# Page pool used for the split activations in the paired loads of the output and down projections

A Trainium2 kernel in Tile, reviewed for correctness before it was run.

## The reference

~~~python
import jax, jax.numpy as jnp
from jax import lax
import numpy as np
D_MODEL = 1024
BATCH = 1
SEQ = 2048
DEPTH = 1
LRU_HEADS = 16
LRU_HEAD_DIM = 64
D_LRU = LRU_HEADS * LRU_HEAD_DIM
SC_GROUPS = 8
SC_GROUP_DIM = 64
D_SC = SC_GROUPS * SC_GROUP_DIM
D_MIX = D_LRU + D_SC
D_IN = 2 * D_LRU + 3 * D_SC
LRU_CONV_WIDTH = 4
SC_CONV_WIDTH = 3
RG_C = 8.0
D_FF = 3 * D_MODEL
FFN_CONV_WIDTH = 3
EPS = 1e-6
kernel_name = "hymba_style_rglru_shortconv_convffn"
def rms_norm(x, g):
    xf = x.astype(jnp.float32)
    y = xf * lax.rsqrt(jnp.mean(xf * xf, axis=-1, keepdims=True) + EPS)
    return (y * g.astype(jnp.float32)).astype(x.dtype)
def causal_dwconv(x, w):
    k_width = w.shape[0]
    s = x.shape[1]
    xp = jnp.pad(x, ((0, 0), (k_width - 1, 0), (0, 0)))
    y = xp[:, 0:s] * w[0]
    for k in range(1, k_width):
        y = y + xp[:, k:k + s] * w[k]
    return y
def rg_lru(x, wa, ba, wx, bx, lam):
    bsz, s, c = x.shape
    xh = x.reshape(bsz, s, LRU_HEADS, LRU_HEAD_DIM)
    r = jax.nn.sigmoid(jnp.einsum('bshi,hij->bshj', xh, wa).reshape(bsz, s, c) + ba)
    i = jax.nn.sigmoid(jnp.einsum('bshi,hij->bshj', xh, wx).reshape(bsz, s, c) + bx)
    log_a = -RG_C * r.astype(jnp.float32) * jax.nn.softplus(-lam.astype(jnp.float32))
    a = jnp.exp(log_a)
    mult = jnp.sqrt(-jnp.expm1(2.0 * log_a))
    b = mult * (i * x).astype(jnp.float32)
    def combine(left, right):
        a1, b1 = left
        a2, b2 = right
        return a1 * a2, a2 * b1 + b2
    _, h = lax.associative_scan(combine, (a, b), axis=1)
    return h.astype(x.dtype)
def setup_inputs(seed: int = 0) -> dict:
    key = jax.random.key(seed)
    ks = jax.random.split(key, 20)
    f32 = jnp.float32
    res_scale = (2.0 * DEPTH) ** -0.5
    x = jax.random.normal(ks[0], (BATCH, SEQ, D_MODEL), f32)
    norm1_g = 1.0 + 0.02 * jax.random.normal(ks[1], (DEPTH, D_MODEL), f32)
    w_in = jax.random.normal(ks[2], (DEPTH, D_MODEL, D_IN), f32) * D_MODEL ** -0.5
    lru_conv_w = jax.random.normal(ks[3], (DEPTH, LRU_CONV_WIDTH, D_LRU), f32) * LRU_CONV_WIDTH ** -0.5
    lru_conv_b = 0.02 * jax.random.normal(ks[4], (DEPTH, D_LRU), f32)
    lru_wa = jax.random.normal(ks[5], (DEPTH, LRU_HEADS, LRU_HEAD_DIM, LRU_HEAD_DIM), f32) * LRU_HEAD_DIM ** -0.5
    lru_ba = 0.02 * jax.random.normal(ks[6], (DEPTH, D_LRU), f32)
    lru_wx = jax.random.normal(ks[7], (DEPTH, LRU_HEADS, LRU_HEAD_DIM, LRU_HEAD_DIM), f32) * LRU_HEAD_DIM ** -0.5
    lru_bx = 0.02 * jax.random.normal(ks[8], (DEPTH, D_LRU), f32)
    u = jax.random.uniform(ks[9], (DEPTH, D_LRU), f32, minval=0.9, maxval=0.999)
    a0 = u ** (1.0 / RG_C)
    lru_lambda = jnp.log(a0) - jnp.log1p(-a0)
    sc_conv_w = jax.random.normal(ks[10], (DEPTH, SC_CONV_WIDTH, D_SC), f32) * SC_CONV_WIDTH ** -0.5
    w_out = jax.random.normal(ks[11], (DEPTH, D_MIX, D_MODEL), f32) * D_MIX ** -0.5 * res_scale
    norm2_g = 1.0 + 0.02 * jax.random.normal(ks[12], (DEPTH, D_MODEL), f32)
    w_up = jax.random.normal(ks[13], (DEPTH, D_MODEL, 2 * D_FF), f32) * D_MODEL ** -0.5
    ffn_conv_w = jax.random.normal(ks[14], (DEPTH, FFN_CONV_WIDTH, 2 * D_FF), f32) * FFN_CONV_WIDTH ** -0.5
    w_down = jax.random.normal(ks[15], (DEPTH, D_FF, D_MODEL), f32) * D_FF ** -0.5 * res_scale
    final_g = 1.0 + 0.02 * jax.random.normal(ks[16], (D_MODEL,), f32)
    return {"x": x, "norm1_g": norm1_g, "w_in": w_in, "lru_conv_w": lru_conv_w,
            "lru_conv_b": lru_conv_b, "lru_wa": lru_wa, "lru_ba": lru_ba, "lru_wx": lru_wx,
            "lru_bx": lru_bx, "lru_lambda": lru_lambda, "sc_conv_w": sc_conv_w, "w_out": w_out,
            "norm2_g": norm2_g, "w_up": w_up, "ffn_conv_w": ffn_conv_w, "w_down": w_down,
            "final_g": final_g}
def reference(x, norm1_g, w_in, lru_conv_w, lru_conv_b, lru_wa, lru_ba, lru_wx, lru_bx,
              lru_lambda, sc_conv_w, w_out, norm2_g, w_up, ffn_conv_w, w_down, final_g):
    splits = [D_LRU, 2 * D_LRU, 2 * D_LRU + D_SC, 2 * D_LRU + 2 * D_SC]
    for l in range(DEPTH):
        h = rms_norm(x, norm1_g[l])
        z = jnp.einsum('bsd,de->bse', h, w_in[l])
        lru_x, lru_gate, sc_b, sc_c, sc_x = jnp.split(z, splits, axis=-1)
        lru_x = causal_dwconv(lru_x, lru_conv_w[l]) + lru_conv_b[l]
        y_lru = rg_lru(lru_x, lru_wa[l], lru_ba[l], lru_wx[l], lru_bx[l], lru_lambda[l]) \
            * jax.nn.gelu(lru_gate)
        y_sc = sc_b * causal_dwconv(sc_c * sc_x, sc_conv_w[l])
        y_mix = jnp.concatenate([y_lru, y_sc], axis=-1)
        x = x + jnp.einsum('bse,ed->bsd', y_mix, w_out[l])
        h = rms_norm(x, norm2_g[l])
        u = causal_dwconv(jnp.einsum('bsd,df->bsf', h, w_up[l]), ffn_conv_w[l])
        gate, up = jnp.split(u, 2, axis=-1)
        x = x + jnp.einsum('bsf,fd->bsd', jax.nn.gelu(gate) * up, w_down[l])
    return rms_norm(x, final_g)
_drawn_inputs = setup_inputs
def setup_inputs(seed=0):
    import zlib
    import numpy as np
    out = dict(_drawn_inputs(seed))
    spreads = {}
    factors = {'norm1_g': 3.493,
     'lru_ba': 55.859,
     'lru_bx': 57.883,
     'norm2_g': 17.363,
     'final_g': 8.176,
     'lru_conv_b': 5.713}
    for name, (base, spread) in spreads.items():
        noise = np.random.default_rng([zlib.crc32(name.encode()), seed]).standard_normal(out[name].shape)
        drawn = base * np.exp(spread * noise) if base else spread * noise
        out[name] = __import__('jax').numpy.asarray(drawn.astype(out[name].dtype))
    for name, factor in factors.items():
        out[name] = (out[name] * factor).astype(out[name].dtype)
    return out
~~~

## The kernel before

This version deadlocked:

~~~text
DeadlockException: Deadlock detected!
Tile wh_d1_1_23_16205 (needed by I-16210, InstActivation from kernel.py::135) is waiting for a slot of tag 'w' of pool 'sb' (bufs=10); all of that tag's slots are held by wh_d1_1_20_16172, wh_d1_1_21_16179, wh_d1_1_22_16198, wl_d1_1_20_16173, wl_d1_1_21_16180, wl_d1_1_22_16199, yb_d1_1_20_16174, yb_d1_1_21_16181, yb_d1_1_22_16200, yb_d1_1_23_16207.
If the tiles on a line above must be live at the same time, raise bufs= for their tag or give some of them another tag.
  line 714, in kernel: with tile.TileContext(nc) as tc:
~~~

~~~python
from contextlib import ExitStack
import concourse.bass as bass
import concourse.tile as tile
from concourse import mybir
from concourse._compat import with_exitstack
F32 = mybir.dt.float32
F32R = mybir.dt.float32r
AF = mybir.ActivationFunctionType
ALU = mybir.AluOpType
P = 128
D = 1024
S = 2048
KC = D // P
T = 1024
NB = 512
NH = S // T
NLRU = 8
NSC = 4
NFF = 24
UNITS = [(u[0], int(u[1])) for u in "L0 L1 S0 L2 L3 S1 L4 L5 S2 L6 L7 S3".split()]
EPS = 1e-6
HP = 120
HW = 90
WARM = 11
NOUT = NLRU + NSC
LASTK = 4
O_G1, O_G2, O_GF = 0, 8, 16
O_LCW = 24
O_LCB = O_LCW + 32
O_BA = O_LCB + 8
O_BX = O_BA + 8
O_LAM = O_BX + 8
O_SCW = O_LAM + 8
O_FCW = O_SCW + 12
NPAR = O_FCW + 144
@with_exitstack
def block_kernel(
    ctx: ExitStack,
    tc: tile.TileContext,
    xT: bass.AP,
    w_in: bass.AP,
    w_gate: bass.AP,
    w_out: bass.AP,
    w_up: bass.AP,
    w_down: bass.AP,
    par: bass.AP,
    yT: bass.AP,
):
    nc = tc.nc
    ctx.enter_context(tc.manual_schedule(engines={mybir.EngineType.PE, mybir.EngineType.SP}))
    cp = ctx.enter_context(tc.tile_pool(name="cp", bufs=1))
    sb = ctx.enter_context(tc.tile_pool(name="sb", bufs=1))
    ub = ctx.enter_context(tc.tile_pool(name="ub", bufs=1))
    dr = ctx.enter_context(tc.tile_pool(name="dr", bufs=1, space=bass.MemoryType.DRAM))
    pp = ctx.enter_context(tc.tile_pool(name="pp", bufs=8, space=bass.MemoryType.PSUM))
    prm = cp.tile([P, NPAR], F32, name="prm")
    nc.sync.dma_start(prm, par)
    ones = cp.tile([P, P], F32, name="ones")
    nc.gpsimd.memset(ones, 1.0 / D)
    ones_r = cp.tile([P, P], F32R, name="ones_r")
    nc.scalar.activation(ones_r, ones, AF.Copy)
    eps = cp.tile([P, 1], F32, name="eps")
    nc.gpsimd.memset(eps, EPS)
    c8 = cp.tile([P, NLRU], F32, name="c8")
    nc8 = cp.tile([P, NLRU], F32, name="nc8")
    xl_halo = cp.tile([P, NLRU, 3], F32, name="xl_halo")
    h_last = cp.tile([P, NLRU], F32, name="h_last")
    p_halo = cp.tile([P, NSC, 2], F32, name="p_halo")
    u_halo = cp.tile([P, 2 * NFF, 2], F32, name="u_halo")
    y_d = [[dr.tile([P, T], F32, name=f"y_d{h}_{k}") for k in range(NOUT)] for h in range(NH)]
    f_d = [[dr.tile([P, T], F32, name=f"f_d{h}_{k}") for k in range(NFF)] for h in range(NH)]
    x2_d = [[dr.tile([2, P, T], F32, name=f"x2_d{h}_{m}") for m in range(KC // 2)] for h in range(NH)]
    x3_d = [dr.tile([2, P, T], F32, name=f"x3_d{m}") for m in range(KC // 2)]
    def col(o):
        return prm[:, o : o + 1]
    def page(name, tag, bufs):
        return sb.tile([P, 2, NB], F32, name=name, tag=tag, bufs=bufs)
    def act(name):
        return page(name, "act", 28)
    def wpage(name):
        return page(name, "w", 10)
    def tmp(name):
        return page(name, "tmp", 6)
    def big(name):
        return ub.tile([P, T + 3], F32, name=name, tag="u", bufs=4)
    def raw_tile(name):
        return sb.tile([P, 6, NB], F32, name=name, tag="wr", bufs=2)
    def pst(name):
        return pp.tile([P, NB], F32, name=name, tag="ps")
    def pst2(name):
        return [pst(f"{name}_b{b}") for b in range(T // NB)]
    def flat(t):
        return t.rearrange("p a b -> p (a b)")
    def r32(ap):
        return ap.bitcast(F32R)
    def blk(b):
        return slice(b * NB, (b + 1) * NB)
    def decay_rates():
        z = cp.tile([P, NLRU], F32, name="dz")
        t = cp.tile([P, NLRU], F32, name="dt")
        e = cp.tile([P, NLRU], F32, name="de")
        s2 = cp.tile([P, NLRU], F32, name="ds2")
        lam = prm[:, O_LAM : O_LAM + NLRU]
        nc.vector.tensor_scalar(z, lam, -1.0, None, ALU.mult)
        nc.vector.tensor_tensor(z, z, lam, ALU.max)
        nc.scalar.activation(t, z, AF.Tanh, scale=1.0 / 16.0)
        nc.vector.tensor_scalar(e, t, 1.0, None, ALU.add)
        nc.vector.reciprocal(e, e)
        nc.vector.tensor_scalar(t, t, -1.0, 1.0, ALU.mult, ALU.add)
        nc.vector.tensor_tensor(e, e, t, ALU.mult)
        for _ in range(3):
            nc.vector.tensor_tensor(e, e, e, ALU.mult)
        nc.vector.tensor_scalar(t, e, 2.0, None, ALU.add)
        nc.vector.reciprocal(t, t)
        nc.vector.tensor_tensor(t, t, e, ALU.mult)
        nc.vector.tensor_tensor(s2, t, t, ALU.mult)
        nc.vector.tensor_scalar(e, s2, 1.0 / 21.0, None, ALU.mult)
        for k in range(9, 0, -1):
            nc.vector.scalar_tensor_tensor(e, e, 1.0 / (2 * k + 1), s2, ALU.add, ALU.mult)
        nc.vector.scalar_tensor_tensor(e, e, 1.0, t, ALU.add, ALU.mult)
        nc.vector.tensor_scalar(t, lam, -1.0, 0.0, ALU.mult, ALU.max)
        nc.vector.scalar_tensor_tensor(t, e, 2.0, t, ALU.mult, ALU.add)
        nc.vector.tensor_scalar(c8, t, 8.0, None, ALU.mult)
        nc.vector.tensor_scalar(nc8, t, -8.0, None, ALU.mult)
    waiting = []
    def defer(n, dst, src):
        waiting.append([n, dst, src])
    def tick():
        for w in waiting:
            w[0] -= 1
        while waiting and waiting[0][0] <= 0:
            _, dst, src = waiting.pop(0)
            nc.sync.dma_start(dst, src)
    def split(hi, lo, src):
        nc.scalar.activation(r32(hi), src, AF.Copy)
        nc.vector.tensor_tensor(r32(lo), src, hi, ALU.subtract)
    def mm3(ps, w, x, first, last):
        (whi, wlo), (xhi, xlo) = w, x
        for i, (a, b) in enumerate(((whi, xhi), (whi, xlo), (wlo, xhi))):
            nc.tensor.matmul(ps, r32(a), r32(b), start=(first and i == 0), stop=(last and i == 2))
    def load_parts(src, name, parts):
        raw = flat(raw_tile(f"wr_{name}"))
        hi = flat(wpage(f"wh_{name}"))
        lo = flat(wpage(f"wl_{name}"))
        n = T // parts
        for i in range(parts):
            ks = slice(i * n, (i + 1) * n)
            nc.sync.dma_start(raw[:, ks], src[:, ks])
            with tc.high_priority(offset=HW):
                split(hi[:, ks], lo[:, ks], raw[:, ks])
            yield hi, lo
    def load_weights(src, name):
        out = next(load_parts(src, name, 1))
        tick()
        return out
    def wcol(hl, k):
        s = slice(k * P, (k + 1) * P)
        return hl[0][:, s], hl[1][:, s]
    def product_step(ps, w, x, first, last):
        (whi, wlo), (xhi, xlo) = w, x
        for i, (a, b) in enumerate(((whi, xhi), (whi, xlo), (wlo, xhi))):
            for t in range(T // NB):
                nc.tensor.matmul(
                    ps[t], r32(a), r32(b[:, blk(t)]), start=(first and i == 0), stop=(last and i == 2)
                )
    def product(ps, wts, acts):
        n = len(acts)
        for k in range(n):
            product_step(ps, wcol(wts, k), acts[k], k == 0, k == n - 1)
    def add_square(acc, src, first, name, eng):
        if first:
            nc.scalar.activation(acc, src, AF.Square)
        else:
            sq = flat(tmp(f"sq_{name}"))[:, : src.shape[-1]]
            nc.scalar.activation(sq, src, AF.Square)
            eng.tensor_tensor(acc, acc, sq, ALU.add)
    def mean_split(acc, name):
        n = acc.shape[-1]
        hi = flat(tmp(f"rh_{name}"))[:, :n]
        lo = flat(tmp(f"rl_{name}"))[:, :n]
        with tc.high_priority(offset=HP):
            split(hi, lo, acc)
        return hi, lo
    def inv_rms(acc, name, parts=None):
        n = acc.shape[-1]
        hi, lo = parts or mean_split(acc, name)
        pss = [pst(f"ms_{name}_{t}") for t in range(0, n, NB)]
        for t in range(0, n, NB):
            nc.tensor.matmul(pss[t // NB], ones_r, r32(hi[:, t : t + NB]), start=True, stop=False)
            nc.tensor.matmul(pss[t // NB], ones_r, r32(lo[:, t : t + NB]), start=False, stop=True)
        with tc.high_priority(offset=HP):
            y = flat(tmp(f"ry_{name}"))[:, :n]
            for b, p in enumerate(pss):
                nc.scalar.activation(y[:, blk(b)], p, AF.Abs_reciprocal_sqrt, bias=eps)
                nc.vector.scalar_tensor_tensor(acc[:, blk(b)], p, EPS, y[:, blk(b)], ALU.add, ALU.mult)
            nc.vector.scalar_tensor_tensor(acc, acc, -0.5, y, ALU.mult, ALU.mult)
            nc.vector.scalar_tensor_tensor(acc, acc, 1.5, y, ALU.add, ALU.mult)
        return acc
    def with_halo(name, n, half, store):
        t = big(name)
        if half == 0:
            nc.gpsimd.memset(t[:, 0:n], 0.0)
        else:
            nc.gpsimd.tensor_copy(t[:, 0:n], store)
        return t
    def keep_halo(t, n, half, store):
        if half < NH - 1:
            nc.gpsimd.tensor_copy(store, t[:, T : T + n])
    def conv(dst, src, taps, o_w, bias=None):
        last = taps - 1
        if bias is None:
            nc.scalar.activation(dst, src[:, last : last + T], AF.Copy, scale=col(o_w + last))
        else:
            nc.scalar.activation(dst, src[:, last : last + T], AF.Identity, scale=col(o_w + last), bias=bias)
        for k in range(last - 1, -1, -1):
            nc.vector.scalar_tensor_tensor(dst, src[:, k : k + T], col(o_w + k), dst, ALU.mult, ALU.add)
    def lru_conv(c, half, ps, rs):
        xl = with_halo(f"xl{half}_{c}", 3, half, xl_halo[:, c, :])
        evac(xl[:, 3 : 3 + T], ps, rs)
        keep_halo(xl, 3, half, xl_halo[:, c, :])
        cv = flat(act(f"cv{half}_{c}"))
        conv(cv, xl, 4, O_LCW + 4 * c, bias=col(O_LCB + c))
        xc = (flat(act(f"xch{half}_{c}")), flat(act(f"xcl{half}_{c}")))
        split(xc[0], xc[1], cv)
        return xc, cv
    def lru_gate(c, half, ps, rs):
        g = flat(act(f"g{half}_{c}"))
        evac(g, ps, rs)
        return g
    def gate_weights(c, half):
        raw = flat(tmp(f"gr{half}_{c}"))[:, : 2 * P]
        nc.sync.dma_start(raw, w_gate[c])
        gw = flat(act(f"gw{half}_{c}"))
        hi, lo = gw[:, 0 : 2 * P], gw[:, 2 * P : 4 * P]
        with tc.high_priority(offset=HW):
            split(hi, lo, raw)
        return hi, lo
    def lru_gates(c, half, xc, gw):
        pss = []
        for g, name in enumerate("ri"):
            ps = pst2(f"z{name}{half}_{c}")
            product_step(ps, wcol(gw, g), xc, True, True)
            pss.append(ps)
        return pss
    def lru_scan(c, half, cv, g, ps_r, ps_i):
        n = f"{half}_{c}"
        r, i, a = (flat(act(f"{x}{n}")) for x in "ria")
        with tc.high_priority(offset=HP):
            for dst, ps, o in ((r, ps_r, O_BA), (i, ps_i, O_BX)):
                for b, p in enumerate(ps):
                    nc.scalar.activation(dst[:, blk(b)], p, AF.Sigmoid, bias=col(o + c))
        nc.vector.tensor_tensor(i, i, cv, ALU.mult)
        m = cv
        nc.scalar.activation(a, r, AF.Exp, scale=nc8[:, c : c + 1])
        nc.scalar.activation(m, r, AF.Tanh, scale=c8[:, c : c + 1])
        nc.scalar.activation(r, a, AF.Square)
        nc.vector.scalar_tensor_tensor(m, r, 1.0, m, ALU.add, ALU.mult)
        nc.scalar.activation(m, m, AF.Sqrt)
        nc.vector.tensor_tensor(i, i, m, ALU.mult)
        h = r
        init = 0.0 if half == 0 else h_last[:, c : c + 1]
        nc.vector.tensor_tensor_scan(h, a, i, init, ALU.mult, ALU.add)
        if half < NH - 1:
            nc.gpsimd.tensor_copy(h_last[:, c : c + 1], h[:, T - 1 : T])
        nc.scalar.activation(g, g, AF.Gelu_apprx_tanh)
        nc.vector.tensor_tensor(h, g, h, ALU.mult)
        return h
    def in_product(o, half, acts):
        ps = pst2(f"zin{half}_{o}")
        product(ps, load_weights(w_in[o], f"in{half}_{o}"), acts)
        return ps
    def evac(dst, ps, rs):
        with tc.high_priority(offset=HP):
            for b, p in enumerate(ps):
                nc.vector.tensor_tensor(dst[:, blk(b)], p, rs[:, blk(b)], ALU.mult)
    def sc_first(s, half, acts, rs, ps):
        cc = flat(act(f"cc{half}_{s}"))
        evac(cc, ps, rs)
        ps = in_product(24 + s, half, acts)
        pr = with_halo(f"pr{half}_{s}", 2, half, p_halo[:, s, :])
        evac(pr[:, 2 : 2 + T], ps, rs)
        nc.vector.tensor_tensor(pr[:, 2 : 2 + T], pr[:, 2 : 2 + T], cc, ALU.mult)
        keep_halo(pr, 2, half, p_halo[:, s, :])
        return pr
    def sc_second(s, half, acts, rs, pr):
        ps = in_product(16 + s, half, acts)
        sbt = flat(act(f"sb{half}_{s}"))
        evac(sbt, ps, rs)
        cv = flat(act(f"sv{half}_{s}"))
        conv(cv, pr, 3, O_SCW + 3 * s)
        nc.vector.tensor_tensor(cv, cv, sbt, ALU.mult)
        return cv
    def x_prep(half, k, acc, parts=1):
        x = big(f"x{half}_{k}")[:, :T]
        hi = flat(act(f"xh{half}_{k}"))
        lo = flat(act(f"xl{half}_{k}"))
        g = col(O_G1 + k)
        n = T // parts
        for i in range(parts):
            ts = slice(i * n, (i + 1) * n)
            nc.sync.dma_start(x[:, ts], xT[k, :, half * T + i * n : half * T + (i + 1) * n])
            nc.scalar.activation(r32(hi[:, ts]), x[:, ts], AF.Copy, scale=g)
            nc.vector.scalar_tensor_tensor(r32(lo[:, ts]), x[:, ts], g, hi[:, ts], ALU.mult, ALU.subtract)
        add_square(acc, x, k == 0, f"a{half}_{k}", nc.gpsimd if half == 0 else nc.vector)
        return hi, lo
    def first_product(unit):
        kind, c = unit
        return c if kind == "L" else 20 + c
    def in_phase(half, acts, acc, between):
        if half == 0:
            acts = []
            loads = [load_parts(w_in[o], f"in{half}_{o}", KC // 2) for o in (0, NLRU)]
            wts = [None, None]
            pss = [pst2(f"zin{half}_{o}") for o in (0, NLRU)]
            for k in range(KC):
                for i, ld in enumerate(loads):
                    wts[i] = next(ld, wts[i])
                acts.append(x_prep(half, k, acc, 2 if k == 0 else 1))
                for ps, wt in zip(pss, wts):
                    product_step(ps, wcol(wt, k), acts[k], k == 0, k == KC - 1)
        else:
            pss = [in_product(o, half, acts) for o in (0, NLRU)]
        rs = inv_rms(acc, f"a{half}")
        if half == 0:
            decay_rates()
        gw = gate_weights(0, half)
        xc, cv = lru_conv(0, half, pss[0], rs)
        cur = (xc, cv, lru_gate(0, half, pss[1], rs))
        ps_n = None
        for n, (kind, c) in enumerate(UNITS):
            nxt = UNITS[n + 1] if n + 1 < len(UNITS) else None
            if kind == "L":
                if len(cur) < 3:
                    cur = (*cur, lru_gate(c, half, in_product(NLRU + c, half, acts), rs))
                xc, cv, g = cur
                ps_n = in_product(first_product(nxt), half, acts)
                gates = lru_gates(c, half, xc, gw)
                if c + 1 < NLRU:
                    gw = gate_weights(c + 1, half)
                if nxt[0] == "L":
                    cur = lru_conv(nxt[1], half, ps_n, rs)
                y = lru_scan(c, half, cv, g, *gates)
            else:
                pr = sc_first(c, half, acts, rs, ps_n)
                y = sc_second(c, half, acts, rs, pr)
                if nxt is not None:
                    ps_n = in_product(first_product(nxt), half, acts)
                    cur = lru_conv(nxt[1], half, ps_n, rs)
            defer(4, y_d[half][n], y)
            between(n)
    def load_k2(src, spilled, t, k, name):
        raw = raw_tile(f"wr_{name}_{k}")
        w = raw[:, 0:4, :].rearrange("p (k a) c -> p k (a c)", k=2)
        nc.sync.dma_start(w, src[k : k + 2].rearrange("k p m -> p k m"))
        for i in range(2):
            nc.sync.dma_start(raw[:, 4 + i, :], spilled[k + i][:, blk(t)])
        tick()
        out = []
        for i in range(2):
            hi = flat(wpage(f"wh_{name}_{k + i}"))
            lo = flat(wpage(f"wl_{name}_{k + i}"))
            yb = wpage(f"yb_{name}_{k + i}")
            with tc.high_priority(offset=HW):
                split(yb[:, 0, :], yb[:, 1, :], raw[:, 4 + i, :])
                split(hi, lo, w[:, i, :])
            out.append(((hi, lo), yb))
        return out
    def project(half, nk, src, spilled, name, residual, done, beside, late=None, last_k=0):
        step = 0
        for t in range(T // NB):
            pss = [pst(f"{name}{half}_{t}_{i}") for i in range(KC)]
            fin = last_k if t == T // NB - 1 else 0
            held = []
            res = None
            def steps(k, wt, yb, ms):
                for m in ms:
                    mm3(pss[m], wcol(wt, m), (yb[:, 0, :], yb[:, 1, :]), k == 0, k == nk - 1)
            wts = None
            for k in range(nk):
                if k % 2 == 0:
                    wts = load_k2(src, spilled, t, k, f"{name}{half}_{t}")
                wt, yb = wts[k % 2]
                if k == nk - 4:
                    res = [residual(t, i) for i in range(KC // 2)]
                if t > 0 and late is not None and k < 2:
                    steps(k, wt, yb, range(6))
                    held.append((k, wt, yb))
                    if k == 1:
                        late()
                        for h in held:
                            steps(*h, (6, 7))
                        held = []
                elif k >= nk - fin:
                    held.append((k, wt, yb))
                else:
                    steps(k, wt, yb, range(KC))
                beside(step)
                step += 1
            for i in range(KC // 2):
                for m in (2 * i, 2 * i + 1) if held else ():
                    for h in held:
                        steps(*h, (m,))
                    with tc.high_priority(offset=HP):
                        nc.vector.tensor_tensor(res[i][:, m % 2, :], pss[m], res[i][:, m % 2, :], ALU.add)
                    done(t, i, res[i], m % 2)
                if not held:
                    with tc.high_priority(offset=HP):
                        for m in range(2):
                            nc.vector.tensor_tensor(res[i][:, m, :], pss[2 * i + m], res[i][:, m, :], ALU.add)
                    done(t, i, res[i], None)
    def add_squares(acc, t, i, r, name):
        a = acc[:, blk(t)]
        sq = tmp(f"sq_{name}_{t}_{i}")
        nc.scalar.activation(flat(sq), flat(r), AF.Square)
        if i == 0:
            nc.vector.tensor_tensor(a, sq[:, 0, :], sq[:, 1, :], ALU.add)
        else:
            nc.vector.tensor_tensor(a, a, sq[:, 0, :], ALU.add)
            nc.vector.tensor_tensor(a, a, sq[:, 1, :], ALU.add)
    def res_page(name):
        return ub.tile([P, 2, NB], F32, name=name, tag="u", bufs=4)
    def x_residual(half):
        def get(t, i):
            r = res_page(f"xr{half}_{t}_{i}")
            o = half * T + t * NB
            nc.sync.dma_start(r, xT[2 * i : 2 * i + 2, :, o : o + NB].rearrange("m p c -> p m c"))
            return r
        return get
    def x2_residual(half, alloc):
        def get(t, i):
            r = alloc(f"x2r{half}_{t}_{i}")
            nc.sync.dma_start(r, x2_d[half][i][:, :, blk(t)].rearrange("m p c -> p m c"))
            return r
        return get
    def store_pair(dst, t, r):
        defer(1, dst[:, :, blk(t)].rearrange("m p c -> p m c"), r)
    def h_prep(half, k, rs):
        a = big(f"ha{half}_{k}")[:, :T]
        b = big(f"hb{half}_{k}")[:, :T]
        for t, kk in ((a, k), (b, k + 4)):
            nc.sync.dma_start(t, x2_d[half][kk // 2][kk % 2])
            nc.vector.scalar_tensor_tensor(t, t, col(O_G2 + kk), rs, ALU.mult, ALU.mult)
        c = flat(tmp(f"hc{half}_{k}"))
        q = flat(tmp(f"hq{half}_{k}"))[:, :NB]
        t0, t1 = blk(0), blk(1)
        nc.vector.tensor_tensor(c[:, t0], a[:, t0], a[:, t1], ALU.subtract)
        nc.vector.scalar_tensor_tensor(c[:, t1], c[:, t0], -1.0, b[:, t1], ALU.mult, ALU.subtract)
        nc.vector.tensor_tensor(a[:, t1], b[:, t1], a[:, t1], ALU.subtract)
        nc.vector.scalar_tensor_tensor(q, c[:, t1], -1.0, b[:, t0], ALU.mult, ALU.subtract)
        out = {}
        for t, names in ((a, ("B11", "T3")), (b, ("B21", "B22")), (c, ("T1", "T2"))):
            hi, lo = act(f"hh{names[0]}{half}_{k}"), act(f"hl{names[0]}{half}_{k}")
            split(flat(hi), flat(lo), t)
            for i, n in enumerate(names):
                out[n] = (hi[:, i, :], lo[:, i, :])
        t4 = act(f"ht{half}_{k}")
        split(t4[:, 0, :], t4[:, 1, :], q)
        out["T4"] = (t4[:, 0, :], t4[:, 1, :])
        return out
    def up_weights(half, j):
        n = f"up{half}_{j}"
        raw = raw_tile(f"wr_{n}")
        for dst, ch in ((raw[:, 1:4:2, :], j), (raw[:, 0:3:2, :], NFF + j)):
            nc.sync.dma_start(dst, w_up[ch].rearrange("p (h c) -> p h c", h=2))
        tick()
        def two(lo_i, hi_i, name):
            src = raw[:, lo_i : hi_i + 1 : hi_i - lo_i, :]
            hi, lo = wpage(f"wh{name}_{n}"), wpage(f"wl{name}_{n}")
            split(hi, lo, src)
            return [(hi[:, i, :], lo[:, i, :]) for i in range(2)]
        def add(o, a, b):
            nc.vector.tensor_tensor(raw[:, o, :], raw[:, a, :], raw[:, b, :], ALU.add)
        w22, w12 = two(2, 3, "a")
        add(2, 2, 0)
        add(4, 2, 1)
        w11, s2 = two(1, 4, "b")
        add(1, 1, 0)
        add(0, 4, 3)
        s3, s1 = two(1, 2, "c")
        d = wpage(f"whd_{n}")
        split(d[:, 0, :], d[:, 1, :], raw[:, 0, :])
        return {"W11": w11, "W12": w12, "W22": w22, "S1": s1, "S2": s2, "S3": s3, "S4": (d[:, 0, :], d[:, 1, :])}
    class Pair:
        def __init__(self, half, j, hs):
            self.half, self.j, self.hs = half, j, hs
            self.wt = up_weights(half, j)
            self.x, self.a, self.c = None, None, None
        def run(self, ps, w, x, first, last):
            hi, lo = self.wt[w]
            for k in range(4):
                s = slice(k * P, (k + 1) * P)
                f, l = first and k == 0, last and k == 3
                for i, (p, o) in enumerate(((hi, 0), (hi, 1), (lo, 0))):
                    nc.tensor.matmul(
                        ps,
                        r32(p[:, s]),
                        r32(self.hs[k][x][o]),
                        start=f and i == 0,
                        stop=l and i == 2,
                        skip_group_check=True,
                    )
        def copy(self, dst):
            with tc.high_priority(offset=HP):
                nc.scalar.activation(dst, self.x, AF.Copy)
        def add(self, dst, ps):
            with tc.high_priority(offset=HP):
                nc.vector.tensor_tensor(dst, ps, dst, ALU.add)
        def begin(self):
            n = f"{self.half}_{self.j}"
            self.ug = with_halo(f"ug{n}", 2, self.half, u_halo[:, self.j, :])
            self.un = with_halo(f"un{n}", 2, self.half, u_halo[:, NFF + self.j, :])
            self.g = [self.ug[:, 2 + b * NB : 2 + (b + 1) * NB] for b in range(2)]
            self.n = [self.un[:, 2 + b * NB : 2 + (b + 1) * NB] for b in range(2)]
            self.x = pst(f"zx{n}")
            self.run(self.x, "W11", "B11", True, False)
            self.copy(self.g[0])
        def sum1(self):
            self.c = pst(f"zc{self.half}_{self.j}")
            self.run(self.c, "S1", "T1", True, False)
        def middle(self):
            self.run(self.x, "S2", "T2", False, False)
            self.copy(self.g[1])
            a = pst(f"za{self.half}_{self.j}")
            self.run(a, "W12", "B21", True, True)
            self.add(self.g[0], a)
            self.run(self.x, "S3", "T3", False, False)
            self.copy(self.n[1])
            self.add(self.n[1], self.c)
        def fourth(self):
            self.run(self.x, "W22", "T4", False, True)
            self.copy(self.n[0])
            keep_halo(self.un, 2, self.half, u_halo[:, NFF + self.j, :])
        def end(self):
            self.run(self.c, "S4", "B22", False, True)
            self.add(self.g[1], self.c)
            keep_halo(self.ug, 2, self.half, u_halo[:, self.j, :])
    def up_rest(half, j, ug, un):
        cg, cu = flat(tmp(f"cg{half}_{j}")), flat(tmp(f"cu{half}_{j}"))
        conv(cu, un, 3, O_FCW + 3 * (NFF + j))
        conv(cg, ug, 3, O_FCW + 3 * j)
        nc.scalar.activation(cg, cg, AF.Gelu_apprx_tanh)
        nc.vector.scalar_tensor_tensor(cu, cg, -1.0, cu, ALU.mult, ALU.mult)
        defer(1, f_d[half][j], cu)
    def up_phase(half, hs, between):
        cur = Pair(half, 0, hs)
        cur.begin()
        cur.sum1()
        for j in range(NFF):
            nxt = Pair(half, j + 1, hs) if j + 1 < NFF else None
            cur.middle()
            if nxt is not None:
                nxt.begin()
            cur.fourth()
            if nxt is not None:
                nxt.sum1()
            cur.end()
            up_rest(half, j, cur.ug, cur.un)
            cur = nxt
            between(j)
    def nothing(_):
        pass
    warm = pst("warm")
    for i in range(WARM):
        nc.tensor.matmul(warm[:, :P], ones, ones, start=True, stop=True)
    def acc_tile(name):
        return flat(tmp(f"ss_{name}"))
    ss1 = [None, None]
    ss2 = [None, None]
    ss1[0] = acc_tile("a0")
    in_phase(0, None, ss1[0], nothing)
    x1 = []
    ss1[1] = acc_tile("a1")
    ss2[0] = acc_tile("b0")
    def x1_beside(s):
        if s in (4, 5, 6, 7, 16, 17, 18, 19):
            x1.append(x_prep(1, len(x1), ss1[1]))
    def out_done(half):
        def done(t, i, r, part):
            store_pair(x2_d[half][i], t, r)
            add_squares(ss2[half], t, i, r, f"b{half}")
        return done
    project(0, NOUT, w_out, y_d[0], "o", x_residual(0), out_done(0), x1_beside)
    rs2 = [[], []]
    def late_mean(acc, name, out, first):
        held = []
        def between(n):
            if n == first:
                held.append(mean_split(acc, name))
            elif n == first + 1:
                out.append(inv_rms(acc, name, held[0]))
        return between
    in_phase(1, x1, ss1[1], late_mean(ss2[0], "b0", rs2[0], 1))
    hs = [[], []]
    ss2[1] = acc_tile("b1")
    def h_beside(half, at):
        def beside(s):
            if s in at:
                hs[half].append(h_prep(half, len(hs[half]), rs2[half][0]))
        return beside
    project(1, NOUT, w_out, y_d[1], "o", x_residual(1), out_done(1), h_beside(0, (3, 6, 16, 18)))
    up_phase(0, hs[0], late_mean(ss2[1], "b1", rs2[1], 1))
    ss3 = acc_tile("c0")
    def down0_done(t, i, r, part):
        store_pair(x3_d[i], t, r)
        add_squares(ss3, t, i, r, "c0")
    project(0, NFF, w_down, f_d[0], "d", x2_residual(0, res_page), down0_done, h_beside(1, (4, 10, 15, 30)))
    rs3 = []
    up_phase(1, hs[1], late_mean(ss3, "c0", rs3, 1))
    def scaled(ap, m, rs):
        nc.vector.scalar_tensor_tensor(ap, ap, col(O_GF + m), rs, ALU.mult, ALU.mult)
    def final0_beside(s):
        if s >= 4 and s % 4 == 0 and s // 4 <= KC // 2:
            i = s // 4 - 1
            for m in range(2):
                t = act(f"fx{i}_{m}")
                nc.sync.dma_start(flat(t), x3_d[i][m])
                scaled(flat(t), 2 * i + m, rs3[0])
                defer(1, yT[2 * i + m, :, 0:T], flat(t))
    accl = [flat(tmp(f"ss_l{t}"))[:, :NB] for t in range(2)]
    kept = [[], []]
    def down1_done(t, i, r, part):
        if part is None:
            kept[t].append(r)
            sq = tmp(f"sq_l_{t}_{i}")
            nc.scalar.activation(flat(sq), flat(r), AF.Square)
            for m in range(2):
                if i == 0 and m == 0:
                    nc.vector.tensor_tensor(accl[t], sq[:, 0, :], sq[:, 1, :], ALU.add)
                elif i > 0:
                    nc.vector.tensor_tensor(accl[t], accl[t], sq[:, m, :], ALU.add)
            return
        if part == 0:
            kept[t].append(r)
        with tc.high_priority(offset=HP):
            add_square(accl[t], r[:, part, :], i == 0 and part == 0, f"l{t}_{i}_{part}", nc.vector)
        if on_pool(2 * i + part):
            nc.scalar.activation(r[:, part, :], r[:, part, :], AF.Copy, scale=col(O_GF + 2 * i + part))
    def on_pool(m):
        return m in (1, 4)
    def store_last(t):
        o = T + t * NB
        for i, r in enumerate(kept[t]):
            nc.sync.dma_start(yT[2 * i : 2 * i + 2, :, o : o + NB].rearrange("m p c -> p m c"), r)
    def late():
        rs = inv_rms(accl[0], "l0")
        for i, r in enumerate(kept[0]):
            for m in range(2):
                scaled(r[:, m, :], 2 * i + m, rs)
    project(1, NFF, w_down, f_d[1], "d", x2_residual(1, act), down1_done, final0_beside, late=late, last_k=LASTK)
    store_last(0)
    rs = inv_rms(accl[1], "l1")
    for i, r in enumerate(kept[1]):
        for m in range(2):
            if on_pool(2 * i + m):
                nc.gpsimd.tensor_tensor(r[:, m, :], r[:, m, :], rs, ALU.mult)
            else:
                scaled(r[:, m, :], 2 * i + m, rs)
    store_last(1)
def _cols(a):
    import numpy as np
    a = np.asarray(a)
    return a.reshape(-1, P).T
def _taps(a):
    import numpy as np
    a = np.asarray(a)
    k, c = a.shape
    return a.reshape(k, c // P, P).transpose(2, 1, 0).reshape(P, -1)
def _arrange(i):
    import numpy as np
    f = {k: np.asarray(v) for k, v in i.items()}
    x = f["x"]
    out = {}
    out["xT"] = x[0].T.reshape(KC, P, S)
    out["w_in"] = f["w_in"][0].reshape(KC, P, 28, P).transpose(2, 1, 0, 3).reshape(28, P, D)
    wg = np.zeros((NLRU, P, 2, P), x.dtype)
    for g, name in enumerate(("lru_wa", "lru_wx")):
        w = f[name][0].reshape(NLRU, 2, 64, 64)
        wg[:, 0:64, g, 0:64] = w[:, 0]
        wg[:, 64:128, g, 64:128] = w[:, 1]
    out["w_gate"] = wg.reshape(NLRU, P, 2 * P)
    w = f["w_out"][0].reshape(NOUT, P, D)
    out["w_out"] = w[[c if kind == "L" else NLRU + c for kind, c in UNITS]]
    out["w_down"] = f["w_down"][0].reshape(NFF, P, D)
    out["w_up"] = f["w_up"][0].reshape(KC, P, 2 * NFF, P).transpose(2, 1, 0, 3).reshape(2 * NFF, P, D)
    out["par"] = np.concatenate(
        [
            _cols(f["norm1_g"][0]),
            _cols(f["norm2_g"][0]),
            _cols(f["final_g"]),
            _taps(f["lru_conv_w"][0]),
            _cols(f["lru_conv_b"][0]),
            _cols(f["lru_ba"][0]),
            _cols(f["lru_bx"][0]),
            _cols(f["lru_lambda"][0]),
            _taps(f["sc_conv_w"][0]),
            _taps(f["ffn_conv_w"][0]),
        ],
        axis=1,
    )
    return {k: np.ascontiguousarray(v) for k, v in out.items()}
_INS = ["xT", "w_in", "w_gate", "w_out", "w_up", "w_down", "par"]
def kernel(**inputs):
    import numpy as np
    import concourse.bacc as bacc
    from concourse.bass_utils import run_bass_kernel_spmd
    nc = bacc.Bacc("TRN2", target_bir_lowering=False, num_devices=1, dynamic_dma_scratch_size=1024)
    arranged = _arrange(inputs)
    arrays, args = {}, []
    for name in _INS:
        a = arranged[name]
        arrays[f"in_{name}"] = a
        args.append(nc.dram_tensor(f"in_{name}", a.shape, mybir.dt.from_np(a.dtype), kind="ExternalInput").ap())
    args.append(nc.dram_tensor("out_yT", (KC, P, S), F32, kind="ExternalOutput").ap())
    with tile.TileContext(nc) as tc:
        block_kernel(tc, *args)
    r = run_bass_kernel_spmd(nc, [arrays], core_ids=[0])
    y = r.results[0]["out_yT"]
    return np.ascontiguousarray(y.reshape(D, S).T).reshape(1, S, D)
~~~

## The change

The final down projection holds back its last four contraction steps, so that each output row block can finish and be squared while the PE still works on the next one. Holding four steps keeps twelve pages alive at once: weight high, weight low and the split activation page for each step. The change passes a page allocator into `load_k2`, so that this one projection takes its activation pages from the `act` pool, which has room once the up phase is over. The other three projections keep using the `w` pool.

~~~diff
--- before.py
+++ after.py
@@ -347,9 +347,9 @@
                     ps_n = in_product(first_product(nxt), half, acts)
                     cur = lru_conv(nxt[1], half, ps_n, rs)
             defer(4, y_d[half][n], y)
             between(n)
-    def load_k2(src, spilled, t, k, name):
+    def load_k2(src, spilled, t, k, name, ypage):
         raw = raw_tile(f"wr_{name}_{k}")
         w = raw[:, 0:4, :].rearrange("p (k a) c -> p k (a c)", k=2)
         nc.sync.dma_start(w, src[k : k + 2].rearrange("k p m -> p k m"))
         for i in range(2):
@@ -358,9 +358,9 @@
         out = []
         for i in range(2):
             hi = flat(wpage(f"wh_{name}_{k + i}"))
             lo = flat(wpage(f"wl_{name}_{k + i}"))
-            yb = wpage(f"yb_{name}_{k + i}")
+            yb = ypage(f"yb_{name}_{k + i}")
             with tc.high_priority(offset=HW):
                 split(yb[:, 0, :], yb[:, 1, :], raw[:, 4 + i, :])
                 split(hi, lo, w[:, i, :])
             out.append(((hi, lo), yb))
@@ -377,9 +377,9 @@
                     mm3(pss[m], wcol(wt, m), (yb[:, 0, :], yb[:, 1, :]), k == 0, k == nk - 1)
             wts = None
             for k in range(nk):
                 if k % 2 == 0:
-                    wts = load_k2(src, spilled, t, k, f"{name}{half}_{t}")
+                    wts = load_k2(src, spilled, t, k, f"{name}{half}_{t}", act if last_k else wpage)
                 wt, yb = wts[k % 2]
                 if k == nk - 4:
                     res = [residual(t, i) for i in range(KC // 2)]
                 if t > 0 and late is not None and k < 2:
~~~

## The check

The check is the build for the chip, then a run in the instruction-level simulator with its race detector on. The run must end, and the outputs must be finite and agree with the reference within bounds. The ways it can end:

A. it passes
B. a data race: two accesses to the same memory (SBUF, PSUM or DRAM) that nothing orders, a PSUM bank conflict among them
C. a semaphore race: a wait that different increments can meet, or an increment or clear that is not ordered with a wait and can change what the wait sees
D. deadlock or hang: instructions wait on each other for ever, whether the build finds the cycle, the simulator stops, or the run times out
E. NaN or inf turns up in an output or on the way
F. wrong values: finite, but they differ from the reference by more than the check allows
G. a read of memory that was never written or still holds another tile's data, or an access out of bounds
H. the build refuses the kernel: no space, an operand or instruction that the hardware rules do not allow, or a check of the builder such as low-precision accumulation
I. the chip stops the program with an error

## The review, before the run

**Slots of tag `w` (10).** In the last call `fin = 4` when t = 1, so k = 20..23 go to `held` and the PE does not touch them until the loop over row blocks.
- Before the change that meant 4 × 3 = 12 pages against 10 slots, which matches the reported holders.
- Now `yb` comes from `act`, so the held set is 4 × 2 = 8.
- While k = 18 and 19 are still unread, wh/wl 18..22 fill all ten slots. wh_23 then waits for k = 18, whose matmuls come earlier in PE order and need nothing later. No cycle.
- In the `late` window, k = 0 and 1 hold four `w` pages. Safe.

**Slots of tag `act` (28).** This is the place that deserves the least trust.
- `h_prep` makes 7 pages for each of 4 k, so `hs[1]` fills the whole tag throughout `up_phase(1)`. The first `yb` must wait for one of those pages.
- Their last readers are the matmuls of Pair 23. Those need only weights already loaded by `up_weights(1, 23)`, so the pages come free with no help from SP. The cost is less prefetch, not a cycle.
- Within the last projection, `kept[0]` and `kept[1]` hold 8 pages and `fx` at most 8. Two `wr` slots and ten `w` slots limit `yb` to about nine in flight. The sum is about 25 even with every peak together. In fact the `fx` pages are stored and gone by k = 18 of t = 0.

**First-write order inside `act` against in-order SP.**
- The order is yb0..yb5, fx0, yb6..yb9, fx1 and so on. At k = 20 it is yb20, yb21, four residual pages, yb22, yb23.
- Each `fx` or residual DMA on SP follows the raw loads that feed the preceding `yb` splits, so SP never waits for a page whose source it has yet to load.
- The `fx` stores leave at the next `tick()`. That call sits behind a raw load whose `wr` slot is released by earlier splits. Closed.

**PSUM.**
- At t = 1 six accumulators are written before `late()`. The mean product takes a seventh bank, and `pss[6]`, `pss[7]` follow. The eighth needs only a t = 0 bank, or the mean bank after its read.
- The held steps k = 20..23 continue with `k == 0` false and stop at `k == nk - 1`. Each accumulator has its own bank, so no start flag clears another group, in line with the zero-region rule on the Trainium skill's PSUM page.

**Tag `tmp` (6).** At the tail the live pages are `accl[1]`, short-lived `sq_l1_*` pages and then rh, rl and ry. `accl[0]` is free after `late()`, and `ss_c0` after fx3. Safe.

**Space and shape.** Both allocators return `[P, 2, NB]` F32 pages, and no `bufs` changed. The SBUF total stays near 224,000 bytes of 229,376. `load_k2` has one caller, and it passes the new argument.

**Values in the tail, which the build never reached before.**
- With `part` 0 and 1, `accl[1]` is started once and then added to seven times.
- Row blocks 1 and 4 are scaled by `final_g` on ACT after their square is read, then multiplied by `rs` on Pool. The others get both factors in `scaled`.
- `kept[0]` is scaled in `late()` and stored by `store_last(0)`.

**DRAM spills.** `f_d[1][22]` and `f_d[1][23]` are both stored at the tick of `load_k2` k = 0, long before the loads at k = 22.

**Up phase signs.** The sums in `up_weights` negate the second row of a Winograd product, so `un` is −up. The −1.0 in `up_rest` restores it.

**Uninitialised reads.** Both halves of `yb` are written by `split`. `fx` and residual pages are filled whole by DMA.

**Ordering.** Every reuse of an `act` slot is between Tile tiles, so Tile orders it.

Chances: A 83%, B 2%, C 1%, D 8%, E 1%, F 2%, G 1%, H 1%, I 1%.

Forecast: A

## The result

The version passed the check. It also gave the right result on a Trainium2 chip.

## Why

**What blocked before.** The earlier run decides this. In the last call of `project`, `elif k >= nk - fin:` puts k = 20..23 into `held` on the second trip of t. The PE reads none of those pages until the loop over row blocks.

In code order, `load_k2` writes `yb_d1_1_23`, then `wh_d1_1_23`, then `wl_d1_1_23`. The held matmuls follow. The ten holders were wh, wl and yb of k = 20, 21, 22, plus `yb_d1_1_23`. Their last readers are the matmuls of the last row block, m = 7.

The PE follows code order (`manual_schedule`). Ahead of those matmuls stands the k = 23 step of m = 0, which needs `wh_d1_1_23`. So the split that writes `wh_d1_1_23` waited for the holders, and the holders waited for a later point on a PE that needed that split. Twelve pages were needed and there were ten slots.

**Why it holds now.** `act if last_k else wpage` moves the four yb pages to `act`, which leaves 4 × 2 = 8 held pages in `w`. `wh_d1_1_23` can wait for a page of an earlier step, whose matmuls come before the held block and need nothing later. The same kernel with only this difference builds, ends and matches the reference.

**Why `act` has room.** At the start of this call `hs[1]` still fills all 28 pages (7 from each of four `h_prep` calls). Their last readers are the matmuls of the last `Pair`, earlier in PE order and fed by loads that SP issues earlier. At the tail the live set is four pages of `kept[0]`, four of `kept[1]` and four held yb pages: 12 of 28. The `fx` pages come and go during t = 0, because `beside` stops making them at step 16.

The yb pages are also taken in an order that SP can serve. The raw loads that feed a split stand ahead of any later residual or `fx` load on SP.

**Slips that would have broken it (not run, by count).**
- Passing `act` to every projection. In the first down projection `h_beside(1, (4, 10, 15, 30))` completes `hs[1]` at k = 6 of t = 1. From there all 28 pages stay held until `up_phase(1)`. The yb page of k = 8 would wait for them, while the PE stands before that phase. The second output projection has the same shape, with its last `h_prep` at step 18. The condition on `last_k` therefore matters.
- Raising `bufs` of `w` instead. With 11 slots `wl_d1_1_23` would still lack a page. Twelve would add 8,192 bytes to about 223,970, above the 229,376 bytes per partition that the Trainium skill's SBUF page gives.
- `LASTK = 6` would again hold twelve `w` pages.

**The tail that the first build never got through.** At t = 1 six accumulators, the mean product of `late()` and `pss[6]` take eight PSUM banks. `pss[7]` takes the mean's bank once ACT and the vector engine have read it, which needs no later matmul. `accl[1]` is started by the first `add_square` and added to seven times. The `final_g` scaling of blocks 1 and 4 follows the square that reads the same bytes, and Tile orders the two. The output check covers these values.

**Not settled.** No time is shown, so the cost of less prefetch where `hs[1]` gives way to the yb pages is unknown. The peak use of `act` was counted and not printed by any run.

## On a chip

A simulator pass leaves open whether a chip also gives the right result. Here a run on a Trainium2 chip also gave the right result, which closes that for these inputs. Speed stays open, since no timing is shown.

## The review in hindsight

The forecast was right. The step that decided it was the count "so the held set is 4 × 2 = 8", followed by naming what `wh_23` then waits for: k = 18, "whose matmuls come earlier in PE order". The review did not stop there. It asked whether the new tag could block in its turn, found that `hs[1]` "fills the whole tag throughout `up_phase(1)`", and closed the point with the PE order of the last pair.

One step is loosely worded. On PSUM it says "The eighth needs only a t = 0 bank, or the mean bank after its read", without saying whether that is the eighth bank or the eighth accumulator. Six accumulators, the mean and `pss[6]` already use all eight banks, so only the mean's bank can serve `pss[7]`. The conclusion stands because the readers of that bank do not depend on later matmuls.

The review also left unsaid why the second output projection and the first down projection must keep `wpage`. Counting `hs` against 28 there would have shown that the condition is needed.

## What to carry to other kernels

When work is held back, count every page that stays live until the held block runs, and compare the sum with the slots of each tag. When the cure is to move tiles to another tag, count that tag's long-lived tiles at every call site. Where they and the moved tiles do not fit in the slots together, check that the last readers of the tiles that must give way come earlier in the in-order engine's program than the readers of the moved tiles. Here only the one call whose tag is about to empty takes the new pool, and the deadlock at ten slots was gone.
